# Third seven-product group in the first half of the FFN down projection, with rescheduled strips and PLE start

A Trainium2 kernel in raw Bass, reviewed for correctness before it was run.

## The reference

~~~python
import jax
import jax.numpy as jnp
from jax import lax
import numpy as np
D_MODEL = 2048
BATCH = 1
SEQ = 256
DEPTH = 1
HEAD_DIM = 128
HA = 8
HA_KV = 2
H_IDX = 16
D_IDX = 64
TOPK_MAX = 256
HB = 8
ROPE_THETA = 500000.0
ROT_A = HEAD_DIM // 4
ROT_IDX = D_IDX // 4
Q_BLOCK = 128
D_FF = -(-8 * D_MODEL // (3 * 256)) * 256
D_PLE = 256
EPS = 1e-6
NEG_INF = float('-inf')
SPLIT_SIZES = (
    HA * HEAD_DIM,
    HA_KV * HEAD_DIM,
    HA_KV * HEAD_DIM,
    H_IDX * D_IDX,
    D_IDX,
    H_IDX,
    HB * HEAD_DIM,
    HB * HEAD_DIM,
    HB * HEAD_DIM,
    HB,
    D_MODEL,
    D_MODEL,
)
N_IN = sum(SPLIT_SIZES)
kernel_name = 'hybrid_dsa_fox_gated_block'
def rmsnorm(x, g):
    xf = x.astype(jnp.float32)
    xf = xf * lax.rsqrt(jnp.mean(xf * xf, axis=-1, keepdims=True) + EPS)
    return (xf * g.astype(jnp.float32)).astype(x.dtype)
def partial_rope(x, pos, rot):
    half = rot // 2
    inv_freq = ROPE_THETA ** (-jnp.arange(half, dtype=jnp.float32) / half)
    ang = pos.astype(jnp.float32)[:, :, None] * inv_freq
    cos = jnp.cos(ang)[:, :, None, :]
    sin = jnp.sin(ang)[:, :, None, :]
    x1 = x[..., :half].astype(jnp.float32)
    x2 = x[..., half:rot].astype(jnp.float32)
    rotated = jnp.concatenate([x1 * cos - x2 * sin, x2 * cos + x1 * sin], axis=-1).astype(x.dtype)
    return jnp.concatenate([rotated, x[..., rot:]], axis=-1)
def to_blocks(a):
    b, t = a.shape[:2]
    return jnp.moveaxis(a.reshape(b, t // Q_BLOCK, Q_BLOCK, *a.shape[2:]), 1, 0)
def from_blocks(a):
    a = jnp.moveaxis(a, 0, 1)
    return a.reshape(a.shape[0], a.shape[1] * a.shape[2], *a.shape[3:])
def dsa_sparse_attention(q, k, v, q_idx, k_idx, w_idx, top_k):
    t_len = q.shape[1]
    group = HA // HA_KV
    scale = HEAD_DIM ** -0.5
    key_pos = jnp.arange(t_len)
    t_blocks = key_pos.reshape(t_len // Q_BLOCK, Q_BLOCK)
    gather = jax.vmap(lambda table, idx: table[idx])
    def block(args):
        qb, qib, wib, tb = args
        nb = qb.shape[0]
        dots = jnp.einsum('bqhd,bsd->bqhs', qib, k_idx).astype(jnp.float32)
        score = jnp.einsum('bqh,bqhs->bqs', wib.astype(jnp.float32), jax.nn.relu(dots))
        causal = key_pos[None, :] <= tb[:, None]
        score = jnp.where(causal[None], score, NEG_INF)
        _, sel = lax.top_k(score, top_k)
        valid = sel <= tb[None, :, None]
        k_sel = gather(k, sel)
        v_sel = gather(v, sel)
        qg = qb.reshape(nb, Q_BLOCK, HA_KV, group, HEAD_DIM)
        logits = jnp.einsum('bqngd,bqsnd->bqngs', qg, k_sel).astype(jnp.float32) * scale
        logits = jnp.where(valid[:, :, None, None, :], logits, NEG_INF)
        prob = jax.nn.softmax(logits, axis=-1).astype(v.dtype)
        out = jnp.einsum('bqngs,bqsnd->bqngd', prob, v_sel)
        return out.reshape(nb, Q_BLOCK, HA * HEAD_DIM)
    out = lax.map(block, (to_blocks(q), to_blocks(q_idx), to_blocks(w_idx), t_blocks))
    return from_blocks(out)
def forgetting_attention(q, k, v, log_fcum):
    t_len = q.shape[1]
    scale = HEAD_DIM ** -0.5
    key_pos = jnp.arange(t_len)
    t_blocks = key_pos.reshape(t_len // Q_BLOCK, Q_BLOCK)
    c_keys = jnp.swapaxes(log_fcum, 1, 2)
    def block(args):
        qb, cb, tb = args
        nb = qb.shape[0]
        logits = jnp.einsum('bqhd,bshd->bhqs', qb, k).astype(jnp.float32) * scale
        logits = logits + jnp.swapaxes(cb, 1, 2)[..., None] - c_keys[:, :, None, :]
        causal = key_pos[None, :] <= tb[:, None]
        logits = jnp.where(causal[None, None], logits, NEG_INF)
        prob = jax.nn.softmax(logits, axis=-1).astype(v.dtype)
        out = jnp.einsum('bhqs,bshd->bqhd', prob, v)
        return out.reshape(nb, Q_BLOCK, HB * HEAD_DIM)
    out = lax.map(block, (to_blocks(q), to_blocks(log_fcum), t_blocks))
    return from_blocks(out)
def setup_inputs(seed: int = 0) -> dict:
    key = jax.random.key(seed)
    ks = jax.random.split(key, 17)
    f32 = jnp.float32
    def normal(k, shape, fan_in):
        return jax.random.normal(k, shape, f32) * fan_in ** -0.5
    def gain(k, shape):
        return 1.0 + 0.05 * jax.random.normal(k, shape, f32)
    wa = HA * HEAD_DIM
    wb = HB * HEAD_DIM
    return {
        'x': jax.random.normal(ks[0], (BATCH, SEQ, D_MODEL), f32),
        'p': jax.random.normal(ks[1], (DEPTH, BATCH, SEQ, D_PLE), f32),
        'positions': jnp.broadcast_to(jnp.arange(SEQ, dtype=jnp.int32), (BATCH, SEQ)),
        'g_mix': gain(ks[2], (DEPTH, D_MODEL)),
        'w_in': normal(ks[3], (DEPTH, D_MODEL, N_IN), D_MODEL),
        'b_f': 1.0 + 0.5 * jax.random.normal(ks[4], (DEPTH, HB), f32),
        'w_o_a': normal(ks[5], (DEPTH, wa, D_MODEL), wa),
        'w_o_b': normal(ks[6], (DEPTH, wb, D_MODEL), wb),
        'w_out': normal(ks[7], (DEPTH, D_MODEL, D_MODEL), D_MODEL),
        'g_ffn': gain(ks[8], (DEPTH, D_MODEL)),
        'w_ffn_gate': normal(ks[9], (DEPTH, D_MODEL, D_FF), D_MODEL),
        'w_ffn_up': normal(ks[10], (DEPTH, D_MODEL, D_FF), D_MODEL),
        'w_ffn_down': normal(ks[11], (DEPTH, D_FF, D_MODEL), D_FF),
        'g_ple': gain(ks[12], (DEPTH, D_MODEL)),
        'w_ple_gate': normal(ks[13], (DEPTH, D_MODEL, D_MODEL), D_MODEL),
        'w_ple_proj': normal(ks[14], (DEPTH, D_PLE, D_MODEL), D_PLE),
        'g_final': gain(ks[15], (D_MODEL,)),
    }
def reference(x, p, positions, g_mix, w_in, b_f, w_o_a, w_o_b, w_out, g_ffn,
              w_ffn_gate, w_ffn_up, w_ffn_down, g_ple, w_ple_gate, w_ple_proj, g_final):
    b, t_len, _ = x.shape
    top_k = min(TOPK_MAX, t_len // 4)
    split_at = [int(s) for s in np.cumsum(SPLIT_SIZES)[:-1]]
    for i in range(DEPTH):
        h = rmsnorm(x, g_mix[i])
        proj = h @ w_in[i]
        (q_a, k_a, v_a, q_i, k_i, w_i, q_b, k_b, v_b, f_b, gate_a, gate_b) = jnp.split(proj, split_at, axis=-1)
        q_a = partial_rope(q_a.reshape(b, t_len, HA, HEAD_DIM), positions, ROT_A)
        k_a = partial_rope(k_a.reshape(b, t_len, HA_KV, HEAD_DIM), positions, ROT_A)
        v_a = v_a.reshape(b, t_len, HA_KV, HEAD_DIM)
        q_i = partial_rope(q_i.reshape(b, t_len, H_IDX, D_IDX), positions, ROT_IDX)
        k_i = partial_rope(k_i[:, :, None, :], positions, ROT_IDX)[:, :, 0, :]
        w_i = w_i * (H_IDX ** -0.5 * D_IDX ** -0.5)
        out_a = dsa_sparse_attention(q_a, k_a, v_a, q_i, k_i, w_i, top_k)
        log_f = jax.nn.log_sigmoid(f_b.astype(jnp.float32) + b_f[i].astype(jnp.float32))
        log_fcum = jnp.cumsum(log_f, axis=1)
        out_b = forgetting_attention(q_b.reshape(b, t_len, HB, HEAD_DIM),
                                     k_b.reshape(b, t_len, HB, HEAD_DIM),
                                     v_b.reshape(b, t_len, HB, HEAD_DIM), log_fcum)
        y_a = out_a @ w_o_a[i]
        y_b = out_b @ w_o_b[i]
        mixed = jax.nn.sigmoid(gate_a) * y_a + jax.nn.sigmoid(gate_b) * y_b
        x = x + mixed @ w_out[i]
        h = rmsnorm(x, g_ffn[i])
        x = x + (jax.nn.silu(h @ w_ffn_gate[i]) * (h @ w_ffn_up[i])) @ w_ffn_down[i]
        h = rmsnorm(x, g_ple[i])
        x = x + jax.nn.sigmoid(h @ w_ple_gate[i]) * (p[i] @ w_ple_proj[i])
    return rmsnorm(x, g_final)
_drawn_inputs = setup_inputs
def setup_inputs(seed=0):
    import zlib
    import numpy as np
    out = dict(_drawn_inputs(seed))
    spreads = {}
    factors = {'g_ple': 7.262}
    for name, (base, spread) in spreads.items():
        noise = np.random.default_rng([zlib.crc32(name.encode()), seed]).standard_normal(out[name].shape)
        drawn = base * np.exp(spread * noise) if base else spread * noise
        out[name] = jnp.asarray(drawn.astype(out[name].dtype))
    for name, factor in factors.items():
        out[name] = (out[name] * factor).astype(out[name].dtype)
    return out
~~~

## The kernel before

This version passed the check below.

Parts that the change does not touch are left out, as marked.

~~~python
import concourse.bass as bass
from concourse import mybir
F32 = mybir.dt.float32
F32R = mybir.dt.float32r
I32 = mybir.dt.int32
ALU = mybir.AluOpType
ACT = mybir.ActivationFunctionType
AX_X = mybir.AxisListType.X
ds = bass.ds
P = 128
D_MODEL, TOK, D_FF, D_PLE = 2048, 256, 5632, 256
HA, HA_KV, H_IDX, D_IDX, HB, HEAD = 8, 2, 16, 64, 8, 128
ROT_A, ROT_IDX, THETA = HEAD // 4, D_IDX // 4, 500000.0
TOP_K = 64
EPS = 1e-6
KT = D_MODEL // P
KT_O = HA * HEAD // P
KT_FF = D_FF // P
KT_PLE = D_PLE // P
GROUP = 256
SLOTS = 4
KC = 4
WIDE = 512
KW = 2
CHUNK = KC * GROUP
SCALE = HEAD ** -0.5
MASKED = -3.0e38
TAKEN = -3.4e38
TAKEN_BELOW = -3.2e38
FREE = 1
CAT = P + TOK
AT_QA = 0
AT_KA = AT_QA + HA * HEAD
AT_VA = AT_KA + HA_KV * HEAD
AT_QI = AT_VA + HA_KV * HEAD
AT_KI = AT_QI + H_IDX * D_IDX
AT_WI = AT_KI + D_IDX
AT_QB = AT_WI + H_IDX
AT_KB = AT_QB + HB * HEAD
AT_VB = AT_KB + HB * HEAD
AT_FB = AT_VB + HB * HEAD
AT_GA = AT_FB + HB
AT_GB = AT_GA + D_MODEL
U_SMALL = 0
U_QI = U_SMALL + 1
U_QB = U_QI + 4
U_KB = U_QB + 4
U_VB = U_KB + 4
U_GA = U_VB + 4
U_QA = U_GA + 8
U_KA = U_QA + 4
U_VA = U_KA + 1
U_GB = U_VA + 1
U_WO = U_GB + 8
U_OUT = U_WO + 8
U_FFN = U_OUT + 8
N_WIDE = D_MODEL // WIDE
N_FFN = D_FF // WIDE
C_WO, C_OUT, C_FFN = 4 * U_WO, 4 * U_OUT, 4 * U_FFN
K_CH = KT // KW
FF_CH = KT_FF // KW
PLE_CH = K_CH + 1
W_SLOTS, H_SLOTS = 12, 6
HALVES = (5, N_FFN - 5)
HALF = HALVES[0]
LAST_UNITS = (HALF - 1, N_FFN - 1)
GROUPS = 3
BLOCKS_AT = (4, 10, 16)
PLAIN, MIXED = 2 * K_CH, 2 * K_CH + 2 * GROUPS
DOWN_CH = tuple(2 * units for units in HALVES)
DOWN_GROUPS = (2, 3)
DOWN_AT = ((6, 12), (6, 12, 18))
STRIPS = tuple(2 * (DOWN_CH[half] + DOWN_GROUPS[half]) for half in range(2))
UP_FROM = 8
I_DOWN_0 = PLAIN + MIXED * (HALF - 1)
I_REST = I_DOWN_0 + 2 * STRIPS[0]
I_DOWN_1 = I_REST + MIXED * HALVES[1]
I_PLE = I_DOWN_1 + 2 * STRIPS[1]
I_END = I_PLE + PLE_CH * N_WIDE
def unit_at(u):
    if u == 0:
        return 0
    return PLAIN + MIXED * (u - 1) if u < HALF else I_REST + MIXED * (u - HALF)
# ... lines 84 to 89 left out
GROUP_AT = groups_of_units(1, HALF) + groups_of_strips(0) + groups_of_units(HALF, N_FFN) + groups_of_strips(1)
SUMS_BEFORE = {at: 3 * n for n, at in enumerate(GROUP_AT)}
SUM_PIECES = {at + e for at in GROUP_AT for e in (2, 3)}
LOADS = [sum(j % W_SLOTS == i % W_SLOTS and j not in SUM_PIECES for j in range(i + 1)) for i in range(I_END)]
OUT_ORDER = [(n, c) for n in range(D_MODEL // WIDE) for c in range(K_CH)]
OUT_ORDER[6:10] = [(1, 0), (1, 1), (0, 6), (0, 7)]
PLE_ORDER = [(n, c) for n in range(D_MODEL // WIDE) for c in range(PLE_CH)]
PLE_ORDER[7:11] = [(1, 0), (1, 1), (0, 7), (0, 8)]
PLE_DONE = [PLE_ORDER.index((n, K_CH)) + 1 for n in range(D_MODEL // WIDE)]
OUT_DONE = [OUT_ORDER.index((n, K_CH - 1)) + 1 for n in range(D_MODEL // WIDE)]
HOOK = 3
CLOSING = 4
QUAD = 32
QUADS = P // QUAD
MOVES = QUADS * QUADS
T_MIX, T_X, T_FF, T_PLE = 0, 4, 8, 8 + D_FF // WIDE
D_VB = 1 + 4 + 4 + 4
D_QA = D_VB + 2
D_KA = D_QA + 4
D_VA = D_KA + 1
HEADS = HB + HA
W_ROW = D_IDX
F_ROW = 96
F_ROWS = slice(F_ROW, F_ROW + HB)
SMALL = KC * P
STEPS_IDX = H_IDX * D_IDX // P
class Count:
# ... lines 117 to 122 left out
    def enter(self, i, steps, first=0):
        self.fixed -= first * steps
        self.start, self.steps, self.moving = self.fixed, steps, i * steps
    def leave(self, end):
        assert self.fixed - self.start == self.steps, self.fixed - self.start
        self.fixed, self.moving = self.start + end * self.steps, 0
def hybrid_layer(nc, c_rows, x, p, positions, g_mix, w_in, b_f, w_o_a, w_o_b, w_out, g_ffn, w_ffn_gate,
# ... lines 130 to 141 left out
    x_tok = sb("x_tok", 0, [2, D_MODEL])
    heads_o = sb("heads_o", 16, [KT, 2 * TOK], F32R)
    xg = sb("xg", 16, [2, KT, TOK], F32R)
    junk = sb("junk", 16, [2, D_MODEL])
    hn = sb("hn", 48, [KT, 2 * TOK], F32R)
    mixed = sb("mixed", 48, [2, KT, TOK], F32R)
    ff = sb("ff", 48, [2, 4 * HALVES[1], TOK], F32R)
    x_sum = sb("x_sum", 84, [GROUPS, 2, 2, P])
    xs = sb("xs", 96, [2, GROUPS, 2, 2, P], F32R)
    xd_high = sb("xd_high", 68, [DOWN_GROUPS[0], 2, 2, P], F32R)
    xd_low = sb("xd_low", 92, [DOWN_GROUPS[0], 2, 2, P], F32R)
    d_sum = sb("d_sum", 198, [GROUPS, 2, 2, P])
    e_g = sb("e_g", 188, [3, WIDE])
    h_ring = sb("h_ring", 112, [H_SLOTS, CHUNK], F32R)
    w_ring = sb("w_ring", 136, [W_SLOTS, CHUNK])
    l_ring = sb("l_ring", 136, [W_SLOTS, CHUNK], F32R)
    gates = sb("gates", 80, [2, 2, D_MODEL])
    q_idx = sb("q_idx", 80, [KT_O, TOK])
    rope = sb("rope", 104, [4, 2 * TOK])
    ang = sb("ang", 88, [2, TOK])
# ... lines 162 to 227 left out
    acc = nc.alloc_psum_tensor("acc", [P, 4, 512], F32)
    side = nc.alloc_psum_tensor("side", [P, 4, 512], F32)
# ... lines 230 to 233 left out
    def in_quads(t):
        return t.rearrange("p k (b a n) -> p (k b) a n", b=2, a=QUADS)
    def move_quads(eng, t, odd):
        eng.wait_ge(turned, 2 * t + 2)
        for a in range(QUADS):
# ... lines 239 to 241 left out
    S = nc.alloc_semaphore
# ... lines 243 to 287 left out
    def _(sp):
# ... lines 289 to 348 left out
        def load_unit(u):
# ... lines 350 to 367 left out
            load_up(i + 21, u, 7)
        def load_down(i, half, n, c):
            k = 4 * HALF * half + KW * c
            load_piece(i, wdown_t[:, k:k + KW, WIDE * n:WIDE * (n + 1)])
        def load_strips(half, m):
            i, n, groups = strips_at(half, m), 2 * m, DOWN_GROUPS[half]
            for e in range(6):
                load_down(i + e, half, n, groups + e)
            load_down(i + 6, half, n, 0)
            if half == 1 and m == 1:
                move_quads(sp, T_PLE, 0)
            load_down(i + 7, half, n + 1, 0)
            load_down(i + 10, half, n, groups + 6)
            load_down(i + 11, half, n, groups + 7)
            load_down(i + 12, half, n, 1)
            load_down(i + 13, half, n + 1, 1)
            if m == 0:
                move_quads(sp, T_FF + LAST_UNITS[half], 0)
            elif half == 1:
                move_quads(sp, T_PLE + 1, 0)
            up = groups
            if half == 1:
                load_down(i + 16, half, n, 11)
                load_down(i + 17, half, n + 1, up)
                if m == 1:
                    move_quads(sp, T_PLE + 1, 1)
                load_down(i + 18, half, n, 2)
                load_down(i + 19, half, n + 1, 2)
                up += 1
            for e in range(UP_FROM):
                load_down(i + STRIPS[half] - UP_FROM + e, half, n + 1, up + e)
        for c in range(K_CH):
            load_gate(c, 0, c)
        move_quads(sp, T_FF - 1, 0)
        for c in range(K_CH):
            load_up(K_CH + c, 0, c)
        for u in range(1, HALF):
            load_unit(u)
        for m in range(2):
            load_strips(0, m)
        for u in range(HALF, N_FFN):
            load_unit(u)
        for m in range(2):
            load_strips(1, m)
        for at, (n, c) in enumerate(PLE_ORDER):
            cols = slice(WIDE * n, WIDE * (n + 1))
            load_piece(I_PLE + at, wpp_t[:, :, cols] if c == 0 else wpg_t[:, KW * (c - 1):KW * c, cols])
            if at == 6:
                move_quads(sp, T_PLE + N_WIDE - 2, 0)
            if at == PLE_CH + 4:
                move_quads(sp, T_PLE + N_WIDE - 1, 0)
        for n in range(2):
            cols = slice(D_MODEL // 2 * n, D_MODEL // 2 * (n + 1))
            sp.wait_ge(y_ready_0, n + 1)
            sp.dma_start(out_rows[:, 0, cols], out_tok[:, 0, cols]).then_inc(out_stored, 16)
        for n, ready, count in ((3, y_ready_0, 3), (0, y_ready_1, 1), (2, y_ready_0, 4)):
            cols = slice(WIDE * n, WIDE * (n + 1))
            sp.wait_ge(ready, count)
            sp.dma_start(out_rows[:, 1, cols], out_tok[:, 1, cols]).then_inc(out_stored, 16)
        sp.wait_ge(out_stored, 6 * 16)
    @block.gpsimd
    def _(pool):
# ... lines 430 to 452 left out
        for k, t in enumerate((turn, turn_1)):
            chain.step(pool.tensor_scalar(t[:, :, :], ang[:, :, :], 1.0 / two_pi, (0.25, 0.0)[k], ALU.mult, ALU.add))
            chain.step(pool.tensor_scalar(t[:, :, :], t[:, :, :], rounder, None, ALU.add))
            pool.tensor_scalar(t[:, :, :], t[:, :, :], rounder, None, ALU.subtract).then_inc(turns_ready, 1)
        pool.wait_ge(rope_done, 4)
        for e in range(STEPS_IDX):
            pool.wait_ge(dots_done, FREE + e)
            chain.step(pool.tensor_copy(qi_h[:, :], q_idx[:, e, :]))
            pool.tensor_tensor(qi_l[:, :], q_idx[:, e, :], qi_h[:, :].bitcast(F32), ALU.subtract).then_inc(staged, 1)
        def stage_head(head, q_at, kv_at, values):
            pool.wait_ge(qk_done, FREE + head)
# ... lines 464 to 476 left out
    def _(act):
        chain = Count(act, act_step)
        def split_high(u, j):
            act.wait_ge(w_loaded[j], 16 * u)
            act.wait_ge(chunk_used, 4 * (u - 1) + j + 1)
            act.activation(hs[:, j, :], ws[:, j, :], ACT.Copy).then_inc(h_split, 1)
        def split_small(j):
            act.wait_ge(small_loaded[j], 2 * 16)
            act.activation(hs[:, j, 0:SMALL], ws_small[:, j, :], ACT.Copy).then_inc(h_split, 1)
        def take_lo(u_done, g, pair, scale=1.0, bank=acc, dst=None, when=None):
            act.wait_ge(chunk_used, 4 * (u_done + 1) if when is None else when)
            dst = lo[:, pair, :] if dst is None else dst
            act.activation(dst.rearrange("p (m n) -> p m n", m=2), bank[:, 2 * pair:2 * pair + 2, TOK:2 * TOK],
                           ACT.Copy, scale=scale).then_inc(lo_ready, 1)
        act.dma_start(gain_rows[0:KT, :], g_mix[0].rearrange("(t q) -> t q", q=P)).then_inc(g_mix_loaded, 16)
        act.dma_start(pos_i[:, :], positions.partition_broadcast(P)).then_inc(const_loaded, 16)
# ... lines 493 to 496 left out
        act.wait_ge(gain_t, 1)
        act.activation(gains[:, 0:KT], side[:, 0, 0:KT], ACT.Copy).then_inc(gain_ready, 1)
        act.wait_ge(gain_ready, 1)
        for t in range(KT // 2):
# ... lines 501 to 521 left out
        act.wait_ge(r_spread, 1)
        act.activation(r_row[:, :], side[:, 1, 0:TOK], ACT.Copy).then_inc(r_row_ready, 1)
        act.wait_ge(chunk_used, SLOTS)
        act.activation(lo[:, 0, 0:TOK], acc[:, 0, TOK:2 * TOK], ACT.Copy).then_inc(lo_ready, 1)
        def sines(k):
            act.wait_ge(angles, k // 2 + 1)
# ... lines 528 to 532 left out
        act.wait_ge(more_t, 1)
        act.activation(gains[:, KT:3 * KT], side[:, 0, KT:3 * KT], ACT.Copy).then_inc(more_ready, 1)
        split_high(2, 0)
        sines(2)
# ... lines 537 to 621 left out
        def mixed_high(n):
            act.wait_ge(moved, 16 * MOVES * (T_MIX + n + 1))
            act.activation(in_quads(mixed[:, 0, 4 * n:4 * n + 4, :]), by_tile(t_cols), ACT.Copy).then_inc(mix_high, 1)
        act.wait_ge(gate_out, 2 * N_WIDE)
        act.wait_ge(more_ready, 1)
# ... lines 627 to 636 left out
        def squares(stage, n):
# ... lines 638 to 640 left out
            for b in range(2):
                act.activation(sq[:, b, :], x_tok[:, b, WIDE * n:WIDE * (n + 1)], ACT.Square,
                               accum_out=parts_sq[:, stage, b, n:n + 1]).then_inc(x_sq, 1)
        def new_high(stage, n):
            act.wait_ge(moved, 16 * MOVES * ((T_X, T_PLE)[stage] + n + 1))
            for m in range(4):
                k = 4 * n + m
# ... lines 648 to 652 left out
        def piece_high(i):
            j = i % W_SLOTS
            act.wait_ge(ring_loaded[j], 16 * LOADS[i])
            if i >= H_SLOTS:
                act.wait_ge(chunk_used, C_FFN - H_SLOTS + i + 1)
            act.activation(h_ring[:, i % H_SLOTS, :], w_ring[:, j, :], ACT.Copy).then_inc(h_split, 1)
        def piece_highs(first, n):
            for i in range(first, first + n):
                piece_high(i)
        def upper_high(i):
            j, upper = i % W_SLOTS, slice(WIDE, CHUNK)
            act.wait_ge(ring_loaded[j], 16 * LOADS[i])
            act.wait_ge(chunk_used, C_FFN - H_SLOTS + i + 1)
            act.activation(h_ring[:, i % H_SLOTS, upper], w_ring[:, j, upper], ACT.Copy).then_inc(h_split, 1)
        def sums_high(i, sums):
            act.wait_ge(t_sum, sums)
            act.wait_ge(chunk_used, C_FFN - H_SLOTS + i + 1)
            act.activation(h_ring[:, i % H_SLOTS, :], w_ring[:, i % W_SLOTS, :], ACT.Copy).then_inc(h_split, 1)
        def raw_high(i):
            piece_high(i)
# ... lines 673 to 676 left out
        for n in range(N_WIDE):
            split_and_move(C_OUT + 8 * n + 4, T_MIX + N_WIDE - 1 + n)
            if n == 0:
                mixed_high(N_WIDE - 1)
                act.wait_ge(p_t, 1)
                act.activation(p_cols[:, :, 0:TOK], side[:, 2, :].rearrange("p (m n) -> p m n", m=2), ACT.Copy).then_inc(p_high, 1)
            else:
                squares(0, n - 1)
# ... lines 685 to 689 left out
        def ff_hi(u):
            act.wait_ge(moved, (u + T_FF + 1) * (16 * MOVES))
            t = 4 * (u if u < HALF else u - HALF)
            act.activation(in_quads(ff[:, 0, t:t + 4, :]), by_tile(t_cols), ACT.Copy).then_inc(ff_high, 1)
        def ff_unit(u):
            i = unit_at(u)
# ... lines 696 to 709 left out
            act.wait_ge(ff_s, u)
            act.activation(e_g[:, 0, :], side[:, 0, :], ACT.Copy).then_inc(e_first, 1)
            piece_highs(s + 1, 3)
            act.wait_ge(gate_sum, u)
# ... lines 714 to 732 left out
        act.wait_ge(s_summed, 1)
        act.activation(xs[:, 0, :, :, :], x_sum[:, :, :, :, :], ACT.Copy).then_inc(xs_high, 1)
        piece_highs(14, 2)
        piece_highs(PLAIN, 4)
        raw_high(PLAIN + BLOCKS_AT[0])
        for u in range(1, HALF):
            ff_unit(u)
        def strips(half, m):
            i, n = strips_at(half, m), 2 * m
            end = i + STRIPS[half]
            up = end - UP_FROM
            if m == 0:
                act.wait_ge(s_summed, 2 + half)
                dst = (xd_high[:, :, :, :], xs[:, 0, :, :, :])[half]
                act.activation(dst, d_sum[:, 0:DOWN_GROUPS[half], :, :], ACT.Copy).then_inc(xs_high, 1)
            raw_high(i + DOWN_AT[half][0])
            if m == 0:
                move_quads(act, T_FF + LAST_UNITS[half], 1)
            summed_high(i + DOWN_AT[half][0])
            piece_high(i + 10)
            if m == 0:
                ff_hi(LAST_UNITS[half])
            piece_high(i + 11)
            for at in DOWN_AT[half][1:]:
                raw_high(i + at)
                summed_high(i + at)
                if i + at + 4 < up:
                    piece_highs(i + at + 4, 2)
            if half == 1 and m == 1:
                new_high(1, 1)
                squares(1, 1)
            piece_highs(up, H_SLOTS)
            act.wait_ge(chunk_used, C_FFN + up)
            if m == 0:
                act.wait_ge(xs_ready, 2 + half)
            else:
                act.wait_ge((x_half, x_new)[half], (1, 5)[half])
                if half == 1:
                    act.wait_ge(x_sq, 12)
            act.activation(e_g[:, 0, :], side[:, 0, :], ACT.Copy).then_inc(d_first, 1)
            piece_highs(up + H_SLOTS, 3)
            if half == 1:
                move_quads(act, T_PLE + n, 1)
                squares(1, n)
            piece_highs(end + 1, 2)
            if half == 1:
                new_high(1, n)
            piece_high(end + 3)
        for m in range(2):
            strips(0, m)
            if m == 0:
                piece_highs(strips_at(0, 1) + 4, 2)
# ... lines 785 to 791 left out
        def ple_gate(n, b):
            act.activation(sig[:, b, :], acc[:, 2 * ((n + 1) % 2) + b, :], ACT.Sigmoid, scale=rms[:, 1, 1, b:b + 1]).then_inc(ple_sig, 1)
        for n in range(N_WIDE):
            i = I_PLE + PLE_CH * n
            if n == 1:
                piece_highs(i + 6, 2)
            elif n > 1:
                piece_highs(i + 4, 4)
            else:
                piece_highs(i + 4, 2)
                move_quads(act, T_PLE + N_WIDE - 1, 1)
                piece_highs(i + 6, 2)
                new_high(1, 3)
                squares(1, 3)
                act.dma_start(g_out[:, :], g_final.partition_broadcast(P)).then_inc(g_out_loaded, 16)
                root(1)
                act.wait_ge(rms_ready, 2)
            if n > 0:
                squares(2, n - 1)
            piece_highs(i + 8, 7 if n == 0 else min(5, I_END - i - 8))
            if n < N_WIDE - 1:
                act.wait_ge(chunk_used, C_FFN + I_PLE + PLE_DONE[n])
                ple_gate(n, 0)
                ple_gate(n, 1)
        n = N_WIDE - 1
        def last_gate(b):
            act.wait_ge(last_used, b + 1)
            ple_gate(n, b)
        def last_root(b, squares):
# ... lines 821 to 835 left out
        for n in range(2):
            cols = slice(WIDE * n, WIDE * (n + 1))
            act.activation(out_tok[:, 1, cols], out_tok[:, 1, cols], ACT.Copy, scale=rms[:, 2, 1, 1:2]).then_inc(y_ready_1, 1)
        act.wait_ge(y_ready_1, 2)
        act.dma_start(out_rows[:, 1, WIDE:2 * WIDE], out_tok[:, 1, WIDE:2 * WIDE]).then_inc(out_stored, 16)
    @block.vector
    def _(dve):
        chain = Count(dve, dve_step)
        def split_low(u, j):
            dve.wait_ge(h_split, 4 * u + j + 1)
            dve.tensor_tensor(ls[:, j, :], ws[:, j, :], hs[:, j, :].bitcast(F32), ALU.subtract).then_inc(l_split, 1)
        def split_small(j):
            dve.wait_ge(h_split, j + 1)
            dve.tensor_tensor(ls[:, j, 0:SMALL], ws_small[:, j, :], hs[:, j, 0:SMALL].bitcast(F32), ALU.subtract).then_inc(l_split, 1)
        def two(t):
            return t.rearrange("p (m n) -> p m n", m=2)
        def each_two(t):
            return t[:, :].unsqueeze(1).broadcast_to([P, 2, TOK])
        def combine(dst, g, pair, lo_count, scale=1.0, tables=False):
            dve.wait_ge(lo_ready, lo_count)
            ins = dve.scalar_tensor_tensor(dst, acc[:, 2 * pair:2 * pair + 2, 0:TOK], scale, two(lo[:, pair, :]),
# ... lines 857 to 870 left out
        for t in range(KT // 2):
            dve.wait_ge(hn_high, 2 * t + 2)
            for m in range(2):
                k = 2 * t + m
                dve.scalar_tensor_tensor(hn[:, k, TOK:2 * TOK], x_bank(t)[:, m * TOK:(m + 1) * TOK], gains[:, k:k + 1],
                                         hn[:, k, 0:TOK].bitcast(F32), ALU.mult, ALU.subtract).then_inc(hn_ready, 1)
            for j in small_after.get(t, ()):
                split_small(j)
# ... lines 879 to 917 left out
        def split_keys():
            dve.tensor_copy(kib_h[:, :], kib[:, :]).then_inc(small_s, 1)
            dve.wait_ge(small_s, 3)
            dve.tensor_tensor(kib_l[:, :], kib[:, :], kib_h[:, :].bitcast(F32), ALU.subtract).then_inc(small_s, 1)
        def forget_exp():
            dve.wait_ge(f_e, 1)
# ... lines 924 to 929 left out
        def index_weights():
# ... lines 931 to 934 left out
            chain.step(dve.memset(sel[:, :], 0.0))
        def rotate(dst, t, table, swap, mask_rows):
            rows = slice(0, mask_rows)
            chain.step(dve.stream_shuffle(s_b[rows, :], t[rows, :], swap))
# ... lines 939 to 1119 left out
        def piece_low(i):
            j = i % W_SLOTS
            dve.wait_ge(h_split, C_FFN + i + 1)
            dve.tensor_tensor(l_ring[:, j, :], w_ring[:, j, :], h_ring[:, i % H_SLOTS, :].bitcast(F32),
                              ALU.subtract).then_inc(l_split, 1)
        def piece_lows(first, n):
            for i in range(first, first + n):
                piece_low(i)
        def upper_low(i):
            j, upper = i % W_SLOTS, slice(WIDE, CHUNK)
            dve.wait_ge(h_split, C_FFN + i + 1)
            dve.tensor_tensor(l_ring[:, j, upper], w_ring[:, j, upper], h_ring[:, i % H_SLOTS, upper].bitcast(F32),
                              ALU.subtract).then_inc(l_split, 1)
        def halves(t):
            return t.rearrange("p (m n) -> p m n", m=2)
        def sums_1_3(i):
# ... lines 1136 to 1140 left out
            dve.tensor_tensor(halves(w_ring[:, t, :]), by_block[:, 0:4:3, :], by_block[:, 2:3, :].broadcast_to([P, 2, WIDE]),
                              ALU.subtract).then_inc(t_sum, 1)
        def sum_2(i):
            dve.wait_ge(chunk_used, C_FFN - W_SLOTS + i + 4)
# ... lines 1145 to 1147 left out
        def sum_4(i):
            t = (i + 3) % W_SLOTS
            dve.wait_ge(t_sum, SUMS_BEFORE[i] + 2)
            dve.tensor_tensor(w_ring[:, t, WIDE:CHUNK], w_ring[:, i % W_SLOTS, WIDE:CHUNK], w_ring[:, t, 0:WIDE],
                              ALU.subtract).then_inc(t_sum, 1)
        def raw_low(i):
            dve.wait_ge(t_sum, SUMS_BEFORE[i] + 3)
            piece_low(i)
            upper_low(i + 1)
        def summed_low(i):
            piece_lows(i + 2, 2)
        def sum_parts(t, src, groups):
            tiles = src[:, 0, 0:2 * groups, :].bitcast(F32), src[:, 1, 0:2 * groups, :].bitcast(F32)
            chain.step(dve.tensor_tensor(t.rearrange("p g k b n -> p (g k) (b n)"), *tiles, ALU.add))
# ... lines 1162 to 1164 left out
        def block_sums_1_3(t):
            chain.step(dve.tensor_tensor(t[:, :, 0, 0, :], t[:, :, 1, 1, :], t[:, :, 0, 0, :], ALU.subtract))
            dve.tensor_tensor(t[:, :, 1, 0, :], t[:, :, 1, 0, :], t[:, :, 0, 0, :], ALU.subtract).then_inc(s_summed, 1)
        for n in range(N_WIDE):
            split_chunks(C_OUT + 8 * n + 4, 4)
            if n == 0:
                mixed_low(N_WIDE - 1)
                dve.wait_ge(p_high, 1)
                dve.tensor_tensor(p_cols[:, :, TOK:2 * TOK], two(side[:, 2, :]), p_cols[:, :, 0:TOK].bitcast(F32),
                                  ALU.subtract).then_inc(p_ready, 1)
            else:
                new_low(0, n - 1)
# ... lines 1177 to 1182 left out
        def ff_low(u):
            dve.wait_ge(ff_high, u + 1)
            t = 4 * (u if u < HALF else u - HALF)
            dve.tensor_tensor(in_quads(ff[:, 1, t:t + 4, :]), by_tile(t_cols),
                              in_quads(ff[:, 0, t:t + 4, :].bitcast(F32)), ALU.subtract).then_inc(ff_ready, 1)
        def up_sums(u):
            dve.wait_ge(chunk_used, C_FFN + unit_at(u) + MIXED)
# ... lines 1190 to 1197 left out
        def ff_unit(u):
# ... lines 1199 to 1219 left out
            dve.wait_ge(e_first, u)
            dve.wait_ge(ff_ready, u)
            steps = 2 * (u - 1)
            dve.tensor_tensor(e_g[:, 1, :], e_g[:, 0, :], side[:, 1, :], ALU.add).then_inc(e_step, 1)
# ... lines 1224 to 1226 left out
            dve.tensor_tensor(e_u[:, :, :], e_g[:, 1:3, :], side[:, 3:4, :].broadcast_to([P, 2, WIDE]),
                              ALU.subtract).then_inc(e_ready, 1)
            dve.wait_ge(e_ready, u)
            dve.tensor_tensor(e_g[:, 0:3:2, :], e_g[:, 0:3:2, :], acc[:, 2:4, :], ALU.add).then_inc(gate_sum, 1)
# ... lines 1231 to 1236 left out
                sums_1_3(s + BLOCKS_AT[0])
                piece_low(s + 3)
                sum_2(s + BLOCKS_AT[0])
                up_product(u)
                sum_4(s + BLOCKS_AT[0])
                raw_low(s + BLOCKS_AT[0])
            dve.wait_ge(ff_s, u + 1)
            turn_quads(e_u, 0)
            half = u // HALF if u < N_FFN - 1 else 1
            d = d_sum[:, 0:DOWN_GROUPS[half], :, :, :]
            if u == LAST_UNITS[half] - 3:
                if half == 1:
                    dve.wait_ge(xs_ready, 2)
                dve.wait_ge(ff_ready, u)
                sum_parts(d, ff, DOWN_GROUPS[half])
            elif u == LAST_UNITS[half] - 2:
                block_sums_0_2(d)
            elif u == LAST_UNITS[half] - 1:
                block_sums_1_3(d)
        piece_lows(4, 4)
        new_low(0, 3)
        row_sums(0)
        inverse(0)
        piece_lows(8, 4)
        dve.wait_ge(xg_ready, 2 * GROUPS)
        sum_parts(x_sum[:, :, :, :, :], xg, GROUPS)
        block_sums_0_2(x_sum[:, :, :, :, :])
        block_sums_1_3(x_sum[:, :, :, :, :])
        piece_lows(12, 4)
        dve.wait_ge(xs_high, 1)
        dve.tensor_tensor(xs[:, 1, :, :, :], x_sum[:, :, :, :, :], xs[:, 0, :, :, :].bitcast(F32), ALU.subtract).then_inc(xs_ready, 1)
        piece_lows(PLAIN, 3)
        sums_1_3(PLAIN + BLOCKS_AT[0])
# ... lines 1270 to 1279 left out
                                           ALU.mult, ALU.mult)
        ins.then_inc(ff_s, 1)
        dve.wait_ge(ff_s, 1)
        turn_quads(ff_tok, 0)
        for u in range(1, HALF):
            ff_unit(u)
        def strips(half, m):
            i, n = strips_at(half, m), 2 * m
            end = i + STRIPS[half]
            up = end - UP_FROM
            evicted = (x_half, x_new)[half]
            lower, upper = (slice(WIDE * (n + e), WIDE * (n + e + 1)) for e in range(2))
            steps = 4 * (2 * half + m)
            if m == 0:
                piece_lows(i + 4, 2)
            first = i + DOWN_AT[half][0]
            sums_1_3(first)
            sum_2(first)
            if m == 0:
                dve.wait_ge(xs_high, 2 + half)
                high = (xd_high[:, :, :, :, :], xs[:, 0, :, :, :, :])[half]
                low = (xd_low[:, :, :, :, :], xs[:, 1, :, :, :, :])[half]
                dve.tensor_tensor(low, d_sum[:, 0:DOWN_GROUPS[half], :, :, :], high.bitcast(F32), ALU.subtract).then_inc(xs_ready, 1)
            sum_4(first)
            raw_low(first)
            summed_low(first)
            if m == 0:
                ff_low(LAST_UNITS[half])
            for at in DOWN_AT[half][1:]:
                sums_1_3(i + at)
                piece_low(i + at - 2)
                sum_2(i + at)
                piece_low(i + at - 1)
                sum_4(i + at)
                raw_low(i + at)
                summed_low(i + at)
            if half == 1 and m == 1:
                new_low(1, 1)
            piece_lows(up, H_SLOTS)
            dve.wait_ge(d_first, 2 * half + m + 1)
            dve.tensor_tensor(e_g[:, 1, :], e_g[:, 0, :], side[:, 1, :], ALU.add).then_inc(d_step, 1)
            piece_low(up + 6)
            dve.wait_ge(d_step, steps + 1)
            dve.tensor_tensor(e_g[:, 2, :], e_g[:, 1, :], side[:, 2, :], ALU.add).then_inc(d_step, 1)
            piece_low(up + 7)
            dve.wait_ge(d_step, steps + 2)
            dve.tensor_tensor(x_tok[:, :, lower], e_g[:, 0:3:2, :], x_tok[:, :, lower], ALU.add).then_inc(d_step, 1)
            dve.tensor_tensor(x_tok[:, :, upper], e_g[:, 1:3, :], x_tok[:, :, upper], ALU.add).then_inc(d_step, 1)
            piece_low(end)
            dve.wait_ge(d_step, steps + 4)
            dve.tensor_tensor(x_tok[:, :, upper], x_tok[:, :, upper], side[:, 3:4, :].broadcast_to([P, 2, WIDE]),
                              ALU.subtract).then_inc(d_free, 1)
            dve.tensor_tensor(x_tok[:, :, lower], acc[:, 2:4, :], x_tok[:, :, lower], ALU.add).then_inc(evicted, 1)
            if half == 1:
                dve.wait_ge(x_new, 4 + n + 1)
                turn_quads(x_tok, WIDE * n)
            piece_lows(end + 1, 3)
            if half == 1:
                new_low(1, n)
            dve.wait_ge(d_free, 2 * half + m + 1)
            dve.wait_ge(chunk_used, C_FFN + end)
            dve.tensor_tensor(x_tok[:, :, upper], acc[:, 0:2, :], x_tok[:, :, upper], ALU.add).then_inc(evicted, 1)
            if half == 1:
                dve.wait_ge(x_new, 4 + n + 2)
                turn_quads(x_tok, WIDE * (n + 1))
        for m in range(2):
            strips(0, m)
# ... lines 1347 to 1355 left out
        for m in range(2):
            strips(1, m)
            if m == 0:
                piece_lows(strips_at(1, 1) + 4, 2)
        dve.wait_ge(x_new, 8)
        for n in range(N_WIDE):
            i = I_PLE + PLE_CH * n
            pair = (n + 1) % 2
            cols = slice(WIDE * n, WIDE * (n + 1))
            if n == 1:
                piece_lows(i + 6, 2)
            else:
                piece_lows(i + 4, 4)
            if n == 0:
                new_low(1, 3)
                row_sums(1)
                inverse(1)
            piece_lows(i + 8, 7 if n == 0 else min(5, I_END - i - 8))
            if n < N_WIDE - 1:
                dve.wait_ge(ple_sig, 2 * n + 2)
                dve.tensor_tensor(ple[:, :, :], sig[:, :, :], side[:, 2 * pair:2 * pair + 2, :], ALU.mult).then_inc(ple_out, 1)
                dve.wait_ge(ple_out, n + 1)
                dve.tensor_tensor(x_tok[:, :, cols], ple[:, :, :], x_tok[:, :, cols], ALU.add).then_inc(x_new, 1)
                if n == 0:
                    dve.wait_ge(g_out_loaded, 16)
                dve.wait_ge(x_new, 9 + n)
                for b in range(2):
# ... lines 1383 to 1413 left out
    def _(pe):
# ... lines 1415 to 1666 left out
        def block_products(u, g):
# ... lines 1668 to 1671 left out
            if g == 0 and u == 1:
                pe.wait_ge(p_ready, 1)
                pe.wait_ge(xs_ready, 1)
            elif g == 0 and u == HALF:
                pe.wait_ge(d_free, 2)
            elif g == 0:
                pe.wait_ge(e_ready, u - 1)
            up_free = (ff_s, 1) if u == 1 else (x_half, 4) if u == HALF else (up_sum, u - 1)
            seven_products(unit_at(u) + BLOCKS_AT[g], block, sums, g == 0, g == GROUPS - 1, up_free)
        def strip_products(half, m, g):
            def block(q, b):
                return [ff[:, part, KW * g + q, b * P:(b + 1) * P] for part in range(2)]
            def sums(q, b):
                if half == 0:
                    return [xd[:, g, q, b, :] for xd in (xd_high, xd_low)]
                return [xs[:, part, g, q, b, :] for part in range(2)]
            done = LAST_UNITS[half]
            if g == 0 and m == 0:
                pe.wait_ge(e_ready, done)
                pe.wait_ge(xs_ready, 2 + half)
            elif g == 0:
                pe.wait_ge(d_free, 2 * half + 1)
            up_free = (up_sum, done) if m == 0 else ((x_half, 2), (x_new, 6))[half]
            seven_products(strips_at(half, m) + DOWN_AT[half][g], block, sums, g == 0, g == DOWN_GROUPS[half] - 1, up_free)
        def ff_unit(u):
            i = unit_at(u)
            if u == 1:
                pe.wait_ge(ff_silu, 1)
            elif u == HALF:
# ... lines 1701 to 1721 left out
        for u in range(1, HALF):
            ff_unit(u)
        def down_chunk(i, half, m, c, banks, first, last):
            if m == 0:
                pe.wait_ge(ff_ready, HALF * half + (KW * c + 1) // 4 + 1)
            piece_by_token(i, tiles_of_chunk(c), ff, banks, first, last)
        def strips(half, m):
            i, groups = strips_at(half, m), DOWN_GROUPS[half]
            end = i + STRIPS[half]
            if m == 0:
                pe.wait_ge(gate_sum, LAST_UNITS[half])
            else:
                pe.wait_ge((x_half, x_new)[half], (1, 5)[half])
            for e in range(6):
                down_chunk(i + e, half, m, groups + e, gate_banks, whole if e == 0 else going, False)
            strip_products(half, m, 0)
            down_chunk(i + 10, half, m, groups + 6, gate_banks, going, False)
            down_chunk(i + 11, half, m, groups + 7, gate_banks, going, False)
            strip_products(half, m, 1)
            up, first = groups, second
            if half == 1:
                down_chunk(i + 16, half, m, 11, gate_banks, going, False)
                down_chunk(i + 17, half, m, up, up_banks, first, False)
                strip_products(half, m, 2)
                up, first = up + 1, going
            for e in range(UP_FROM):
                down_chunk(end - UP_FROM + e, half, m, up + e, up_banks, first if e == 0 else going, e == UP_FROM - 1)
        for m in range(2):
            strips(0, m)
        for u in range(HALF, N_FFN):
            ff_unit(u)
        for m in range(2):
            strips(1, m)
        for at, (n, c) in enumerate(PLE_ORDER[0:len(PLE_ORDER) - CLOSING]):
            i, pair = I_PLE + at, (n + 1) % 2
            if c == 0:
# ... lines 1758 to 1782 left out
_INS = ["x", "p", "positions", "g_mix", "w_in", "b_f", "w_o_a", "w_o_b", "w_out", "g_ffn", "w_ffn_gate",
        "w_ffn_up", "w_ffn_down", "g_ple", "w_ple_gate", "w_ple_proj", "g_final"]
def kernel(**inputs):
# ... lines 1786 to 1790 left out
    for name in [*_INS, "rope_rows"]:
        a = rope_constants() if name == "rope_rows" else np.ascontiguousarray(inputs[name])
        arrays[f"in_{name}"] = a
        args.append(nc.dram_tensor(f"in_{name}", a.shape, mybir.dt.from_np(a.dtype), kind="ExternalInput").ap())
    out = nc.dram_tensor("out_0", inputs["x"].shape, F32, kind="ExternalOutput").ap()
    c_rows = nc.dram_tensor("c_rows", (HB, TOK), F32, kind="Internal").ap()
# ... lines 1797 to 1800 left out
~~~

## The change

The first half of the down projection gets three seven-product groups per strip instead of two, so one more chunk pair costs seven products instead of eight. The third group's block sums are stored in a new 4 KiB buffer `xd_more`, with split waits `XS_OF`. Strip order, ring positions and split order are recomputed for a 26-piece strip. The opening of the PLE stage is reordered so that squares, root and inverse come before the last transposed columns, whose moves are now all issued from SP.

~~~diff
--- before.py
+++ after.py
@@ -67,12 +67,13 @@
 GROUPS = 3
 BLOCKS_AT = (4, 10, 16)
 PLAIN, MIXED = 2 * K_CH, 2 * K_CH + 2 * GROUPS
 DOWN_CH = tuple(2 * units for units in HALVES)
-DOWN_GROUPS = (2, 3)
-DOWN_AT = ((6, 12), (6, 12, 18))
+DOWN_GROUPS = (3, 3)
+DOWN_AT = ((6, 12, 17), (6, 12, 18))
 STRIPS = tuple(2 * (DOWN_CH[half] + DOWN_GROUPS[half]) for half in range(2))
-UP_FROM = 8
+UP_FROM = (5, 8)
+XS_OF = (2, 4)
 I_DOWN_0 = PLAIN + MIXED * (HALF - 1)
 I_REST = I_DOWN_0 + 2 * STRIPS[0]
 I_DOWN_1 = I_REST + MIXED * HALVES[1]
 I_PLE = I_DOWN_1 + 2 * STRIPS[1]
@@ -147,10 +148,11 @@
     mixed = sb("mixed", 48, [2, KT, TOK], F32R)
     ff = sb("ff", 48, [2, 4 * HALVES[1], TOK], F32R)
     x_sum = sb("x_sum", 84, [GROUPS, 2, 2, P])
     xs = sb("xs", 96, [2, GROUPS, 2, 2, P], F32R)
-    xd_high = sb("xd_high", 68, [DOWN_GROUPS[0], 2, 2, P], F32R)
-    xd_low = sb("xd_low", 92, [DOWN_GROUPS[0], 2, 2, P], F32R)
+    xd_high = sb("xd_high", 68, [2, 2, 2, P], F32R)
+    xd_low = sb("xd_low", 92, [2, 2, 2, P], F32R)
+    xd_more = sb("xd_more", 184, [2, 2, 2, P], F32R)
     d_sum = sb("d_sum", 198, [GROUPS, 2, 2, P])
     e_g = sb("e_g", 188, [3, WIDE])
     h_ring = sb("h_ring", 112, [H_SLOTS, CHUNK], F32R)
     w_ring = sb("w_ring", 136, [W_SLOTS, CHUNK])
@@ -377,26 +379,26 @@
             if half == 1 and m == 1:
                 move_quads(sp, T_PLE, 0)
             load_down(i + 7, half, n + 1, 0)
             load_down(i + 10, half, n, groups + 6)
-            load_down(i + 11, half, n, groups + 7)
+            load_down(i + 11, half, n + 1 - half, (groups, groups + 7)[half])
             load_down(i + 12, half, n, 1)
             load_down(i + 13, half, n + 1, 1)
             if m == 0:
                 move_quads(sp, T_FF + LAST_UNITS[half], 0)
             elif half == 1:
                 move_quads(sp, T_PLE + 1, 0)
-            up = groups
-            if half == 1:
+            if half == 0:
+                load_down(i + 16, half, n + 1, groups + 1)
+            else:
                 load_down(i + 16, half, n, 11)
-                load_down(i + 17, half, n + 1, up)
+                load_down(i + 17, half, n + 1, groups)
                 if m == 1:
                     move_quads(sp, T_PLE + 1, 1)
-                load_down(i + 18, half, n, 2)
-                load_down(i + 19, half, n + 1, 2)
-                up += 1
-            for e in range(UP_FROM):
-                load_down(i + STRIPS[half] - UP_FROM + e, half, n + 1, up + e)
+            load_down(i + DOWN_AT[half][2], half, n, 2)
+            load_down(i + DOWN_AT[half][2] + 1, half, n + 1, 2)
+            for e in range(UP_FROM[half]):
+                load_down(i + STRIPS[half] - UP_FROM[half] + e, half, n + 1, DOWN_CH[half] - UP_FROM[half] + e)
         for c in range(K_CH):
             load_gate(c, 0, c)
         move_quads(sp, T_FF - 1, 0)
         for c in range(K_CH):
@@ -415,8 +417,9 @@
             if at == 6:
                 move_quads(sp, T_PLE + N_WIDE - 2, 0)
             if at == PLE_CH + 4:
                 move_quads(sp, T_PLE + N_WIDE - 1, 0)
+                move_quads(sp, T_PLE + N_WIDE - 1, 1)
         for n in range(2):
             cols = slice(D_MODEL // 2 * n, D_MODEL // 2 * (n + 1))
             sp.wait_ge(y_ready_0, n + 1)
             sp.dma_start(out_rows[:, 0, cols], out_tok[:, 0, cols]).then_inc(out_stored, 16)
@@ -739,13 +742,13 @@
             ff_unit(u)
         def strips(half, m):
             i, n = strips_at(half, m), 2 * m
             end = i + STRIPS[half]
-            up = end - UP_FROM
+            up = end - UP_FROM[half]
             if m == 0:
                 act.wait_ge(s_summed, 2 + half)
-                dst = (xd_high[:, :, :, :], xs[:, 0, :, :, :])[half]
-                act.activation(dst, d_sum[:, 0:DOWN_GROUPS[half], :, :], ACT.Copy).then_inc(xs_high, 1)
+                dst = (xd_high[:, :, :, :, :], xs[:, 0, :, :, :, :])[half]
+                act.activation(dst, d_sum[:, 0:2 + half, :, :, :], ACT.Copy).then_inc(xs_high, 1)
             raw_high(i + DOWN_AT[half][0])
             if m == 0:
                 move_quads(act, T_FF + LAST_UNITS[half], 1)
             summed_high(i + DOWN_AT[half][0])
@@ -755,24 +758,27 @@
             piece_high(i + 11)
             for at in DOWN_AT[half][1:]:
                 raw_high(i + at)
                 summed_high(i + at)
-                if i + at + 4 < up:
-                    piece_highs(i + at + 4, 2)
+                if at != DOWN_AT[half][2]:
+                    piece_highs(i + at + 4, DOWN_AT[half][2] - at - 4)
+                    if half == 0 and m == 0:
+                        act.wait_ge(ff_ready, HALF)
+                        act.activation(xd_more[:, 0, :, :, :], d_sum[:, 2, :, :, :], ACT.Copy).then_inc(xs_high, 1)
             if half == 1 and m == 1:
                 new_high(1, 1)
                 squares(1, 1)
             piece_highs(up, H_SLOTS)
             act.wait_ge(chunk_used, C_FFN + up)
             if m == 0:
-                act.wait_ge(xs_ready, 2 + half)
+                act.wait_ge(xs_ready, XS_OF[half])
             else:
                 act.wait_ge((x_half, x_new)[half], (1, 5)[half])
                 if half == 1:
                     act.wait_ge(x_sq, 12)
             act.activation(e_g[:, 0, :], side[:, 0, :], ACT.Copy).then_inc(d_first, 1)
-            piece_highs(up + H_SLOTS, 3)
             if half == 1:
+                piece_highs(up + H_SLOTS, 3)
                 move_quads(act, T_PLE + n, 1)
                 squares(1, n)
             piece_highs(end + 1, 2)
             if half == 1:
@@ -797,19 +803,19 @@
                 piece_highs(i + 6, 2)
             elif n > 1:
                 piece_highs(i + 4, 4)
             else:
-                piece_highs(i + 4, 2)
-                move_quads(act, T_PLE + N_WIDE - 1, 1)
-                piece_highs(i + 6, 2)
-                new_high(1, 3)
                 squares(1, 3)
                 act.dma_start(g_out[:, :], g_final.partition_broadcast(P)).then_inc(g_out_loaded, 16)
+                piece_highs(i + 4, 3)
                 root(1)
+                piece_highs(i + 7, 2)
+                new_high(1, 3)
+                piece_highs(i + 9, 6)
                 act.wait_ge(rms_ready, 2)
             if n > 0:
                 squares(2, n - 1)
-            piece_highs(i + 8, 7 if n == 0 else min(5, I_END - i - 8))
+                piece_highs(i + 8, min(5, I_END - i - 8))
             if n < N_WIDE - 1:
                 act.wait_ge(chunk_used, C_FFN + I_PLE + PLE_DONE[n])
                 ple_gate(n, 0)
                 ple_gate(n, 1)
@@ -1242,17 +1248,16 @@
                 raw_low(s + BLOCKS_AT[0])
             dve.wait_ge(ff_s, u + 1)
             turn_quads(e_u, 0)
             half = u // HALF if u < N_FFN - 1 else 1
-            d = d_sum[:, 0:DOWN_GROUPS[half], :, :, :]
-            if u == LAST_UNITS[half] - 3:
+            d = d_sum[:, :, :, :, :]
+            if u == LAST_UNITS[half] - 2:
                 if half == 1:
-                    dve.wait_ge(xs_ready, 2)
+                    dve.wait_ge(xs_ready, 3)
                 dve.wait_ge(ff_ready, u)
-                sum_parts(d, ff, DOWN_GROUPS[half])
-            elif u == LAST_UNITS[half] - 2:
+                sum_parts(d, ff, GROUPS)
+            elif u == LAST_UNITS[half] - 1:
                 block_sums_0_2(d)
-            elif u == LAST_UNITS[half] - 1:
                 block_sums_1_3(d)
         piece_lows(4, 4)
         new_low(0, 3)
         row_sums(0)
@@ -1285,9 +1290,9 @@
             ff_unit(u)
         def strips(half, m):
             i, n = strips_at(half, m), 2 * m
             end = i + STRIPS[half]
-            up = end - UP_FROM
+            up = end - UP_FROM[half]
             evicted = (x_half, x_new)[half]
             lower, upper = (slice(WIDE * (n + e), WIDE * (n + e + 1)) for e in range(2))
             steps = 4 * (2 * half + m)
             if m == 0:
@@ -1295,25 +1300,30 @@
             first = i + DOWN_AT[half][0]
             sums_1_3(first)
             sum_2(first)
             if m == 0:
-                dve.wait_ge(xs_high, 2 + half)
+                dve.wait_ge(xs_high, XS_OF[half])
                 high = (xd_high[:, :, :, :, :], xs[:, 0, :, :, :, :])[half]
                 low = (xd_low[:, :, :, :, :], xs[:, 1, :, :, :, :])[half]
-                dve.tensor_tensor(low, d_sum[:, 0:DOWN_GROUPS[half], :, :, :], high.bitcast(F32), ALU.subtract).then_inc(xs_ready, 1)
+                dve.tensor_tensor(low, d_sum[:, 0:2 + half, :, :, :], high.bitcast(F32), ALU.subtract).then_inc(xs_ready, 1)
             sum_4(first)
             raw_low(first)
             summed_low(first)
             if m == 0:
                 ff_low(LAST_UNITS[half])
             for at in DOWN_AT[half][1:]:
                 sums_1_3(i + at)
-                piece_low(i + at - 2)
+                if at != DOWN_AT[0][2]:
+                    piece_low(i + at - 2)
                 sum_2(i + at)
                 piece_low(i + at - 1)
                 sum_4(i + at)
                 raw_low(i + at)
                 summed_low(i + at)
+                if half == 0 and m == 0 and at != DOWN_AT[0][2]:
+                    dve.wait_ge(xs_high, 3)
+                    dve.tensor_tensor(xd_more[:, 1, :, :, :], d_sum[:, 2, :, :, :], xd_more[:, 0, :, :, :].bitcast(F32),
+                                      ALU.subtract).then_inc(xs_ready, 1)
             if half == 1 and m == 1:
                 new_low(1, 1)
             piece_lows(up, H_SLOTS)
             dve.wait_ge(d_first, 2 * half + m + 1)
@@ -1324,18 +1334,21 @@
             piece_low(up + 7)
             dve.wait_ge(d_step, steps + 2)
             dve.tensor_tensor(x_tok[:, :, lower], e_g[:, 0:3:2, :], x_tok[:, :, lower], ALU.add).then_inc(d_step, 1)
             dve.tensor_tensor(x_tok[:, :, upper], e_g[:, 1:3, :], x_tok[:, :, upper], ALU.add).then_inc(d_step, 1)
-            piece_low(end)
+            if half == 1:
+                piece_low(end)
             dve.wait_ge(d_step, steps + 4)
             dve.tensor_tensor(x_tok[:, :, upper], x_tok[:, :, upper], side[:, 3:4, :].broadcast_to([P, 2, WIDE]),
                               ALU.subtract).then_inc(d_free, 1)
             dve.tensor_tensor(x_tok[:, :, lower], acc[:, 2:4, :], x_tok[:, :, lower], ALU.add).then_inc(evicted, 1)
             if half == 1:
                 dve.wait_ge(x_new, 4 + n + 1)
                 turn_quads(x_tok, WIDE * n)
-            piece_lows(end + 1, 3)
-            if half == 1:
+            if half == 0:
+                piece_low(end + 3)
+            else:
+                piece_lows(end + 1, 3)
                 new_low(1, n)
             dve.wait_ge(d_free, 2 * half + m + 1)
             dve.wait_ge(chunk_used, C_FFN + end)
             dve.tensor_tensor(x_tok[:, :, upper], acc[:, 0:2, :], x_tok[:, :, upper], ALU.add).then_inc(evicted, 1)
@@ -1361,17 +1374,21 @@
         for n in range(N_WIDE):
             i = I_PLE + PLE_CH * n
             pair = (n + 1) % 2
             cols = slice(WIDE * n, WIDE * (n + 1))
-            if n == 1:
+            if n == 0:
+                row_sums(1)
+                piece_lows(i + 4, 3)
+                inverse(1)
+                piece_lows(i + 7, 2)
+                new_low(1, 3)
+                piece_lows(i + 9, 6)
+            elif n == 1:
                 piece_lows(i + 6, 2)
             else:
                 piece_lows(i + 4, 4)
-            if n == 0:
-                new_low(1, 3)
-                row_sums(1)
-                inverse(1)
-            piece_lows(i + 8, 7 if n == 0 else min(5, I_END - i - 8))
+            if n > 0:
+                piece_lows(i + 8, min(5, I_END - i - 8))
             if n < N_WIDE - 1:
                 dve.wait_ge(ple_sig, 2 * n + 2)
                 dve.tensor_tensor(ple[:, :, :], sig[:, :, :], side[:, 2 * pair:2 * pair + 2, :], ALU.mult).then_inc(ple_out, 1)
                 dve.wait_ge(ple_out, n + 1)
@@ -1681,15 +1698,19 @@
         def strip_products(half, m, g):
             def block(q, b):
                 return [ff[:, part, KW * g + q, b * P:(b + 1) * P] for part in range(2)]
             def sums(q, b):
+                if half == 0 and g == 2:
+                    return [xd_more[:, part, q, b, :] for part in range(2)]
                 if half == 0:
                     return [xd[:, g, q, b, :] for xd in (xd_high, xd_low)]
                 return [xs[:, part, g, q, b, :] for part in range(2)]
             done = LAST_UNITS[half]
             if g == 0 and m == 0:
                 pe.wait_ge(e_ready, done)
-                pe.wait_ge(xs_ready, 2 + half)
+                pe.wait_ge(xs_ready, XS_OF[half])
+            elif g == 2 and m == 0 and half == 0:
+                pe.wait_ge(xs_ready, 3)
             elif g == 0:
                 pe.wait_ge(d_free, 2 * half + 1)
             up_free = (up_sum, done) if m == 0 else ((x_half, 2), (x_new, 6))[half]
             seven_products(strips_at(half, m) + DOWN_AT[half][g], block, sums, g == 0, g == DOWN_GROUPS[half] - 1, up_free)
@@ -1735,18 +1756,21 @@
             for e in range(6):
                 down_chunk(i + e, half, m, groups + e, gate_banks, whole if e == 0 else going, False)
             strip_products(half, m, 0)
             down_chunk(i + 10, half, m, groups + 6, gate_banks, going, False)
-            down_chunk(i + 11, half, m, groups + 7, gate_banks, going, False)
-            strip_products(half, m, 1)
-            up, first = groups, second
-            if half == 1:
+            if half == 0:
+                down_chunk(i + 11, half, m, groups, up_banks, second, False)
+                strip_products(half, m, 1)
+                down_chunk(i + 16, half, m, groups + 1, up_banks, going, False)
+            else:
+                down_chunk(i + 11, half, m, groups + 7, gate_banks, going, False)
+                strip_products(half, m, 1)
                 down_chunk(i + 16, half, m, 11, gate_banks, going, False)
-                down_chunk(i + 17, half, m, up, up_banks, first, False)
-                strip_products(half, m, 2)
-                up, first = up + 1, going
-            for e in range(UP_FROM):
-                down_chunk(end - UP_FROM + e, half, m, up + e, up_banks, first if e == 0 else going, e == UP_FROM - 1)
+                down_chunk(i + 17, half, m, groups, up_banks, second, False)
+            strip_products(half, m, 2)
+            for e in range(UP_FROM[half]):
+                c = DOWN_CH[half] - UP_FROM[half] + e
+                down_chunk(end - UP_FROM[half] + e, half, m, c, up_banks, going, e == UP_FROM[half] - 1)
         for m in range(2):
             strips(0, m)
         for u in range(HALF, N_FFN):
             ff_unit(u)
~~~

## The check

The check is the build for the chip, then a run in the instruction-level simulator with its race detector on. The run must end, and the outputs must be finite and agree with the reference within bounds. The ways it can end:

A. it passes
B. a data race: two accesses to the same memory (SBUF, PSUM or DRAM) that nothing orders, a PSUM bank conflict among them
C. a semaphore race: a wait that different increments can meet, or an increment or clear that is not ordered with a wait and can change what the wait sees
D. deadlock or hang: instructions wait on each other for ever, whether the build finds the cycle, the simulator stops, or the run times out
E. NaN or inf turns up in an output or on the way
F. wrong values: finite, but they differ from the reference by more than the check allows
G. a read of memory that was never written or still holds another tile's data, or an access out of bounds
H. the build refuses the kernel: no space, an operand or instruction that the hardware rules do not allow, or a check of the builder such as low-precision accumulation
I. the chip stops the program with an error

## The review, before the run

**Strip layout.** `STRIPS` becomes (26, 30).
- Half 0 uses chunks 3..8 at +0..5, groups at +6, +12 and +17, chunk 9 at +10, upper chunks 3 and 4 at +11 and +16, and upper chunks 5..9 at +21..25. Each output column block gets chunks 0..9 once.
- SP loads and PE consumption agree position by position. Half 1 is unchanged (3..11, groups at 6/12/18).

**Split order.** `h_split` and `l_split` count positions, so order matters.
- ACT, half 0: 6..9, 10, 11, 12..15, then `piece_highs(i+16, 1)`, 17..20, `piece_highs(up, 6)` = 21..26, end+1..end+3.
- DVE: 10, 11, 12..15, 16, 17..20, 21..26. `piece_low(up+6)` and `piece_low(up+7)` are now end+1 and end+2, followed by end+3. Nothing is skipped or repeated.

**Ring slots.** Group sums appear to view pieces i and i+1 as neighbours, so i mod 12 must not be 11. The new odd groups are at 121 and 147 (slots 1 and 3). All others are even. `LOADS` and `SUMS_BEFORE` derive from `GROUP_AT`.

**Possible deadlock at +5.** With `groups` = 3, position +5 uses chunk 8, so PE now waits `ff_ready` ≥ 5 there.
- `ff_low(4)` needs `ff_hi(4)`, which ACT issues after `piece_high(i+10)`. That needs `chunk_used` ≥ C_FFN+i+5, and positions 0..4 give exactly that.
- The SP half of the move follows load i+13, which needs only about i+2. It closes with no slack.

**`xd_more`.** It ends at 188, where `e_g` begins, and starts where the weight ring ends.
- ACT writes part 0 after `ff_ready` ≥ HALF. DVE writes part 1 after `xs_high` ≥ 3. PE waits `xs_ready` ≥ 3 at g=2.
- `xs_high` and `xs_ready` each run 1, 2, 3, 4, matching `XS_OF = (2, 4)`.
- The older owner of 184..188 is not shown. The ACT wait fits a buffer last read by `ff_low(4)`, presumably `t_cols`. Its next writer is unit 5, which follows PE's last read through `chunk_used`, DVE and `turned`.
- The xd_more path cannot block. `piece_high(i+16)` needs `chunk_used` i+11, and PE can reach i+15 from lows already made.

**`d_sum`.** `sum_parts` at u=2 reads tiles 0..5 with `ff_ready` ≥ 2; at u=8 it has ≥ 8. Both block-sum steps run at LAST−1, as they do consecutively for `x_sum`. The overwrite in half 1 waits `xs_ready` ≥ 3, which follows both consumers.

**PSUM.**
- Bank acc[0] is opened by the g=0 product after `up_free`. The `second` chunk at +11 comes later and opens acc[1]. Later chunks use `going`.
- Gate and side banks end at g=2, before `up`, so eviction after `chunk_used` C_FFN+up reads finished banks while PE writes only the upper pair. Half 1 already had this pattern.

**Strip end.** DVE needs end+1 and end+2 earlier than before. ACT makes them after `d_first`, needing only `chunk_used` up+1 and up+2, which PE supplies independently.

**PLE start.**
- Pieces 4..14 are each split once on both engines: 4–6, 7–8, 9–14.
- `squares(1, 3)` feeds `row_sums(1)`, then `root(1)`, then `inverse(1)`, with no cycle.
- Both move halves follow load 13, which needs two PLE pieces consumed. These do not need the last columns; position 9, chunk (0, 7), is the first that does.
- `new_high(1, 3)` precedes high 9, and `new_low` precedes low 9.
- The earlier `g_out` DMA follows `squares(1, 3)`. Its count pattern implies a wait on `x_new` ≥ 8, hence all down products done.

**Shapes and numerics.** `xd_more[:, part]` and `d_sum[:, 2]` are both [P,2,2,128]. Another seven-product group adds only a little rounding, and half 1 already uses three.

**Least trusted.** The lifetime of bytes 184..188 and the location of `g_out`, since their overlays are in left-out lines.

Chances: A 0.86, B 0.05, C 0.01, D 0.03, E 0.005, F 0.025, G 0.01, H 0.009, I 0.001.

Forecast: A.

## The result

The version passed the check. It also gave the right result on a Trainium2 chip.

## Why

The change holds because each place where the third group alters a count, an address or a position was altered on every engine that depends on it. No trial leaving a part out is shown, so every slip below is not run.

**Space for the third group.** Half 0 fills 20 of the 24 tiles in each part of `ff`, which leaves 68..72 and 92..96 KiB. Those gaps hold exactly two groups. The diff fixes `xd_high` and `xd_low` at `[2, 2, 2, P]` and puts the third group in `xd_more` at 184, between the end of `w_ring` (136 + 12 × 4 KiB) and `e_g` at 188. Left at `DOWN_GROUPS[0]`, `xd_high` would have grown to 6 KiB and covered 72..74, the first low tiles of `ff`, which are still live.

**Reuse of 184..188.** Before writing `xd_more`, ACT executes `act.wait_ge(ff_ready, HALF)`. `ff_ready` reaches 5 only after `ff_low(4)`, which follows `ff_hi(4)`. This fits `t_cols` as the earlier owner, but that allocation is not printed. The next column move, for unit 5, follows PE's last read through unit 5's own products.

**Semaphore values.** `xs_high` and `xs_ready` now count `x_sum`, groups 0 and 1, the third group, then half 1: 1, 2, 3, 4. `XS_OF = (2, 4)` and the waits for 3 follow this. With the old `2 + half`, half 1 would have waited for 3, a value the third group already supplies. DVE could then have read `xs` before ACT wrote it, and PE could have started early.

**When the sums are read.** Three groups span tiles 0..5, two units of four tiles. `sum_parts` therefore moved from `LAST_UNITS[half] - 3` (u = 1, `ff_ready` ≥ 1) to `- 2` (u = 2, `ff_ready` ≥ 2). At u = 1 only tiles 0..3 were covered by the wait. Half 1 overwrites `d_sum` only after `dve.wait_ge(xs_ready, 3)`, past its last reader.

**The tightest wait.** In code order PE issues positions 0..4 of the first strip and then waits at +5. That position is now chunk 8, whose wait works out to `ff_ready` ≥ 5; before it was chunk 7 and 4. The increment comes from DVE's `ff_low(4)`, which needs ACT's `ff_hi(4)`, placed after `piece_high(i + 10)`. That split needs `chunk_used` to cover positions 0..4, exactly what PE has finished. Had `ff_hi` stood after `piece_high(i + 11)`, ACT would need position +5, where PE waits, and the two would deadlock.

**Order of the splits.** `h_split` and `l_split` count positions. ACT's `DOWN_AT[half][2] - at - 4` gives one piece (+16) in half 0 and two in half 1. DVE's `if at != DOWN_AT[0][2]` skips +15, already made by `summed_low`. At the tail `piece_lows(up, H_SLOTS)` covers `end` itself, so `piece_low(end)` is confined to half 1.

**PLE start.** Pieces 4..14 are split once on each engine. Both halves of the last move follow load 13, which needs only early positions used. Position 9, chunk (0, 7), is the first to need the last columns, and `new_high` and `new_low` precede the splits of that position.

**What stays open.** The inside of `seven_products`, the flag `second`, and the addresses of `t_cols` and `g_out` are in left-out lines. The passing run, race detector on, shows no conflict there but does not show why. The speed effect is not shown.

## On a chip

A simulator pass leaves open whether the chip's own timing and PSUM accumulation bits agree with the model: the Trainium skill, "PSUM — Partial Sum Buffer", says that one accumulation group clearing another's bits gives wrong numbers and no error. The chip run reported above came out right, which answers this for that run only; other timings and inputs are not run.

## The review in hindsight

The forecast of A was right. The deciding step was "Possible deadlock at +5": it worked out that position +5 now uses chunk 8 and waits for `ff_ready` ≥ 5, then matched `piece_high(i+10)` against positions 0..4 and found that it closes with no slack. The semaphore sequence 1, 2, 3, 4 and the split order, written out position by position, closed the next two risks.

The first statement under PSUM went further than the printed lines. "Bank acc[0] is opened by the g=0 product after `up_free`" is given as fact, although the body of `seven_products` and the flag `second` are left out. The old half 1, which used the same `second` chunk between two groups and passed, is the visible support, and under PSUM the review cited half 1 only for the eviction pattern. The lifetime of bytes 184..188 and the place of `g_out` were properly marked as least trusted.

## What to carry to other kernels

When one more item is added to a staged pipeline, recount every wait on the shared counters, changing those that come after the new increment: an old threshold that the new increment already meets lets a later reader through early. When work moves to a new position, recompute which producer that position waits for, and check that neither the producer's engine nor any engine it waits on needs anything beyond the waiter's last finished position. Check also that buffers sized by the item count still fit the gap they were placed in, and that sums over more items read their inputs only after all the producers of those inputs.
